# A change to a kernel

A Trainium2 kernel in raw Bass. Each change is traced through the code before it is run; then its result is given, and at the end why.

## The inputs

From the reference program:

~~~python
D_MODEL = 1024
BATCH = 1
SEQ = 2048
DEPTH = 1
MIX_WIDTH = D_MODEL
RET_WIDTH = MIX_WIDTH // 2
CONV_WIDTH = MIX_WIDTH - RET_WIDTH
RET_HEADS = 4
RET_HEAD_DIM = RET_WIDTH // RET_HEADS
CHUNK = 128
CONV_KERNEL = 31
MEM_LEN = 256
XATTN_HEADS = 4
XATTN_HEAD_DIM = D_MODEL // XATTN_HEADS
D_FF = 4 * D_MODEL
ROPE_THETA = 10000.0
EPS = 1e-6
IN_COLS = 4 * RET_WIDTH + 2 * CONV_WIDTH
kernel_name = "hybrid_retention_conformer_xattn_block"
_drawn_inputs = setup_inputs
def setup_inputs(seed: int = 0) -> dict:
    key = jax.random.key(seed)
    ks = jax.random.split(key, 24)
    f32 = jnp.float32
    def nrm(k, shape, scale):
        return jax.random.normal(k, shape, f32) * scale
    def gain(k, shape):
        return 1.0 + 0.05 * jax.random.normal(k, shape, f32)
    g0 = 1.0 - 2.0 ** (-5.0 - np.arange(RET_HEADS, dtype=np.float32))
    base_logit = jnp.asarray(np.log(g0) - np.log1p(-g0), f32)
    return {
        "x": jax.random.normal(ks[0], (BATCH, SEQ, D_MODEL), f32),
        "mem": jax.random.normal(ks[1], (BATCH, MEM_LEN, D_MODEL), f32),
        "positions": jnp.broadcast_to(jnp.arange(SEQ, dtype=jnp.int32), (BATCH, SEQ)),
        "mix_norm_w": gain(ks[2], (DEPTH, D_MODEL)),
        "w_in": nrm(ks[3], (DEPTH, D_MODEL, IN_COLS), D_MODEL ** -0.5),
        "ret_decay_f": base_logit[None] + 0.1 * jax.random.normal(ks[4], (DEPTH, RET_HEADS), f32),
        "ret_decay_b": base_logit[None] + 0.1 * jax.random.normal(ks[5], (DEPTH, RET_HEADS), f32),
        "ret_gn_w": gain(ks[6], (DEPTH, RET_WIDTH)),
        "ret_gn_b": nrm(ks[7], (DEPTH, RET_WIDTH), 0.02),
        "conv_w": nrm(ks[8], (DEPTH, CONV_KERNEL, 1, CONV_WIDTH), CONV_KERNEL ** -0.5),
        "conv_b": nrm(ks[9], (DEPTH, CONV_WIDTH), 0.02),
        "conv_ln_w": gain(ks[10], (DEPTH, CONV_WIDTH)),
        "conv_ln_b": nrm(ks[11], (DEPTH, CONV_WIDTH), 0.02),
        "w_out": nrm(ks[12], (DEPTH, MIX_WIDTH, D_MODEL), MIX_WIDTH ** -0.5),
        "xattn_norm_w": gain(ks[13], (DEPTH, D_MODEL)),
        "mem_norm_w": gain(ks[14], (DEPTH, D_MODEL)),
        "w_xq": nrm(ks[15], (DEPTH, D_MODEL, D_MODEL), D_MODEL ** -0.5),
        "w_xkv": nrm(ks[16], (DEPTH, D_MODEL, 2 * D_MODEL), D_MODEL ** -0.5),
        "w_xo": nrm(ks[17], (DEPTH, D_MODEL, D_MODEL), D_MODEL ** -0.5),
        "mlp_norm_w": gain(ks[18], (DEPTH, D_MODEL)),
        "w_ff1": nrm(ks[19], (DEPTH, D_MODEL, D_FF), D_MODEL ** -0.5),
        "w_ff2": nrm(ks[20], (DEPTH, D_FF, D_MODEL), D_FF ** -0.5),
        "final_norm_w": gain(ks[21], (D_MODEL,)),
    }
def setup_inputs(seed=0):
    import zlib
    import numpy as np
    out = dict(_drawn_inputs(seed))
    spreads = {}
    factors = {'ret_gn_w': 2.829,
     'ret_gn_b': 7.245,
     'conv_b': 3.812,
     'conv_ln_b': 6.903,
     'xattn_norm_w': 8.0,
     'mem_norm_w': 8.0,
     'mlp_norm_w': 6.601}
    for name, (base, spread) in spreads.items():
        noise = np.random.default_rng([zlib.crc32(name.encode()), seed]).standard_normal(out[name].shape)
        drawn = base * np.exp(spread * noise) if base else spread * noise
        out[name] = __import__('jax').numpy.asarray(drawn.astype(out[name].dtype))
    for name, factor in factors.items():
        out[name] = (out[name] * factor).astype(out[name].dtype)
    return out
~~~

## The kernel

This version passes the check below. Parts that the changes do not touch are left out, as marked.

~~~python
from contextlib import ExitStack
import numpy as np
import concourse.bass as bass
from concourse import mybir
F32 = mybir.dt.float32
F32R = mybir.dt.float32r
I32 = mybir.dt.int32
ALU = mybir.AluOpType
ACT = mybir.ActivationFunctionType
AX = mybir.AxisListType
P = 128
ROPE_THETA = 10000.0
EPS = 1e-6
MAGIC = 1.5 * 2.0 ** 23
TWO_PI_PARTS = (6.28125, 0.0019340515136718750, 1.2556440196931362e-06)
def build(nc, x, mem, positions, mix_norm_w, w_in, ret_decay_f, ret_decay_b, ret_gn_w, ret_gn_b,
          conv_w, conv_b, conv_ln_w, conv_ln_b, w_out, xattn_norm_w, mem_norm_w,
          w_xq, w_xkv, w_xo, mlp_norm_w, w_ff1, w_ff2, final_norm_w, rope_freq, out):
    S, D = x.shape[1], x.shape[2]
    M = mem.shape[1]
    KT = D // P
    NC = 512
    NS = S // NC
    HALF = S // 2
    NH = HALF // NC
    R = ret_gn_w.shape[1]
    CW = conv_b.shape[1]
    CT = CW // P
    TAPS = conv_w.shape[1]
    PAD = TAPS // 2
    HEADS = ret_decay_f.shape[1]
    HD = R // HEADS
    CH = S // P
# ... lines 34 to 37 left out
    KSCALE = float(HD) ** -0.5
    XSCALE = float(XHD) ** -0.5
# ... lines 40 to 59 left out
    xT_d = nc.dram_tensor("xT_d", [KT, P, NS, NC], F32).ap()
    proj_d = nc.dram_tensor("proj_d", [16, P, S], F32).ap()
    conv_d = nc.dram_tensor("conv_d", [CT, P, S], F32).ap()
# ... lines 63 to 68 stand in the diff
            return es.enter_context(nc.semaphore(name))
        def alloc(stack, name, shape, dt):
            return stack.enter_context(nc.sbuf_tensor(name, shape, dt))
        wraw = alloc(es, "wraw", [P, 2, KT, P], F32)
        whi = alloc(es, "whi", [P, 2, KT, P], F32R)
        wlo = alloc(es, "wlo", [P, 2, KT, P], F32R)
        ident = alloc(es, "ident", [P, P], F32)
        mean_mat = alloc(es, "mean_mat", [P, P], F32)
# ... lines 77 to 82 stand in the diff
        ps = es.enter_context(nc.psum_tensor("ps", [P, 8, NC], F32))
        with ExitStack() as s1:
            xhi = alloc(s1, "xhi", [P, KT, NS, NC], F32R)
            xlo = alloc(s1, "xlo", [P, KT, NS, NC], F32R)
# ... lines 87 to 90 left out
            with ExitStack() as s0:
# ... lines 92 to 96 left out
                ssqm = alloc(s0, "ssqm", [P, M], F32)
                vrow, trow = xf[:, 0, 0:P], xf[:, 1, 0:P]
            upad = alloc(s1, "upad", [P, S + 2 * PAD], F32)
            acc = alloc(s1, "acc", [P, S], F32)
# ... lines 101 to 106 stand in the diff
            qb_, qsb, kb_, ksb, vb, gb = (b2(n) for n in ("q_in", "q_sw", "k_in", "k_sw", "v_in", "g_in"))
            q_rot_b, k_rot_b, q_f, q_b = (b2(n) for n in ("q_rot", "k_rot", "q_f", "q_b"))
            cos_t, sin_t = b2("cos_t"), b2("sin_t")
# ... lines 110 to 127 stand in the diff
            ahi, alo, bhi, blo = (b3(n, (P, KT, NH, NC), F32R) for n in ("ahi", "alo", "bhi", "blo"))
            res = b3("res", (P, KT, NH, NC))
# ... lines 130 to 140 left out
        consts = sem("consts")
        vec_in, vec_mm, vec_ok = sem("vec_in"), sem("vec_mm"), sem("vec_ok")
# ... lines 143 to 146 left out
        mm_done = sem("mm_done")
        bank_free = sem("bank_free")
        x_in = [sem("x_in0"), sem("x_in1")]
# ... lines 150 to 167 left out
        def end_phase(eng, n):
            leave_phase(eng)
# ... lines 170 to 177 stand in the diff
        v2 = sem("v2")
# ... lines 179 to 188 stand in the diff
        hi_done, lo_done, z_up = sem("hi_done"), sem("lo_done"), sem("z_up")
# ... lines 190 to 192 left out
        sc_mm, mx_done, nb_done, p_exp, ri_done, p_nrm = (sem(n) for n in ("sc_mm", "mx_done", "nb_done", "p_exp", "ri_done", "p_nrm"))
# ... lines 194 to 228 stand in the diff
            with sp.Fori(0, HEADS) as c:
                for b, (kind, col, _) in enumerate(PROJ):
                    if kind == "K":
                        src = w_xkv[0, :, bass.ds((2 * c + col) * P, P)]
                    elif kind == "V":
                        src = w_xkv[0, :, bass.ds((KT + 2 * c + col) * P, P)]
                    else:
# ... lines 236 to 245 stand in the diff
                    sp.wait_ge(q_rot, h)
# ... lines 247 to 252 stand in the diff
                sp.dma_start(ksb[0:H2, :], proj_d[4 + h, H2:P]).then_inc(l_ks, 16)
                sp.dma_start(ksb[H2:P, :], proj_d[4 + h, 0:H2]).then_inc(l_ks, 16)
                if h:
                    sp.wait_ge(vt_mm, 4 * h)
# ... lines 257 to 282 stand in the diff
                J = J_HALF0 + J_PER_HALF * h
                with sp.Fori(0, KT // 2) as i:
                    for s in range(2):
                        load_weights(J + 2 * i + s, s, w_out[0, :, bass.ds((2 * i + s) * P, P)])
# ... lines 287 to 302 left out
        def _(pool):
            pool.memset(ident[:, :], 0.0).then_inc(consts, 1)
# ... lines 305 to 311 stand in the diff
            pool.wait_ge(vec_ok, 2)
            with pool.Fori(0, NS) as n:
                for k in range(KT):
# ... lines 315 to 317 left out
                    pool.tensor_tensor(xf[:, k % 2, :], xhi[:, k, n, :], xlo[:, k, n, :], ALU.add).then_inc(xf_done, 1)
# ... lines 319 to 337 left out
            pool.iota(io_t[:, 0, :], pattern=[[1, P]], base=0, channel_multiplier=-1,
                      allow_small_or_imprecise_dtypes=True).then_inc(iot, 1)
            pool.iota(io_s[:, 0, :], pattern=[[1, P]], base=1, channel_multiplier=0,
                      allow_small_or_imprecise_dtypes=True).then_inc(iot, 1)
            pool.iota(io_s[:, 1, :], pattern=[[-1, P]], base=P, channel_multiplier=0,
                      allow_small_or_imprecise_dtypes=True).then_inc(iot, 1)
            pool.iota(io_c[:, 0:1], pattern=[[1, 1]], base=P - 1, channel_multiplier=-1,
# ... lines 345 to 362 stand in the diff
                G = G_HALF0 + G_PER_HALF * h
# ... lines 364 to 387 left out
        def _(pe):
            def gemm(bank, slot, hi, lo, n, before=None):
                o = ps[:, bank, 0:n]
                for k in range(KT):
# ... lines 392 to 395 left out
                    last = nc.tensor.matmul(o, wlo[:, slot, k, :], hi(k), start=False, stop=(k == KT - 1))
# ... lines 397 to 403 stand in the diff
                         ident[0:TAPS * CT, 0:TAPS * CT]).then_inc(vec_mm, 1)
            with pe.Fori(0, NS) as n:
                for k in range(KT):
                    if k % 4 == 0:
                        pe.wait_ge(x_in[k // 4], 16 * n + 16)
# ... lines 409 to 428 left out
            with pe.Fori(0, HEADS) as c:
                for b, (kind, col, groups) in enumerate(PROJ):
# ... lines 431 to 438 left out
                    if b >= 2 and PROJ[b - 1][0] == "V":
# ... lines 440 to 442 left out
                        for t in range(2):
                            last = pe.transpose(ps[:, 6 + r, t * P:(t + 1) * P], kz[:, r, t * P:(t + 1) * P], ident[:, :])
                        last.then_inc(vt_mm0, 1)
# ... lines 446 to 459 stand in the diff
                        last = pe.transpose(ps[:, 4 + i, c * P:(c + 1) * P], vb[:, cc * P:(cc + 1) * P], ident[:, :])
                    last.then_inc(vt_mm, 1)
# ... lines 462 to 484 left out
                for i in range(4):
                    pe.wait_ge(s_ev, 4 * h + i + 1)
                    for c in range(4):
# ... lines 488 to 491 left out
                        last = pe.matmul(o, st_b[:, cc, :], q_b[:, cc * P:(cc + 1) * P], start=False, stop=True)
                    last.then_inc(y_mm, 1)
# ... lines 494 to 514 stand in the diff
                if first is not None:
                    first()
                for n in range(NH):
                    pe.matmul(ps[:, 4 + n, :], mean_mat[:, :], ssq[:, n, :], start=True, stop=True).then_inc(n_mm, 1)
            with pe.Fori(0, 2) as h:
# ... lines 520 to 587 left out
                for n in range(NH):
                    pe.wait_ge(f_cp, 16 * h + 8 * n)
                    for k in range(KT):
                        pe.wait_ge(zf, 16 * h + 8 * n + k + 1)
                        for t in range(4):
                            last = pe.transpose(ps[:, 2 * t + k // 4, (k % 4) * P:(k % 4 + 1) * P],
                                                z[:, k % 2, t * P:(t + 1) * P], ident[:, :])
# ... lines 595 to 606 stand in the diff
            for k in range(KT):
                g = G_MEM + k
                act.wait_ge(mm_done, g + 1)
                act.activation(mhi[:, k, :], ps[:, k % 4, 0:M], ACT.Copy).then_inc(hi0, 1)
                act.wait_ge(ssq_done, g + 1)
                act.activation(sq0[:, k % 2, 0:M], ps[:, k % 4, 0:M], ACT.Square).then_inc(sq0_done, 1)
# ... lines 613 to 618 left out
            with act.Fori(0, HEADS) as c:
# ... lines 620 to 634 left out
                def store_kv(slot, order):
# ... lines 636 to 641 stand in the diff
                high(1, 0)
# ... lines 643 to 653 left out
                act.wait_ge(conv_step, TAPS * c + TAPS)
                act.dma_start(conv_d[c], acc[:, :]).then_inc(acc_st, 16)
            for n in range(NS):
# ... lines 657 to 681 stand in the diff
                    act.wait_ge(kt_mm, 4 * h + i + 1)
                    act.activation(k_tok[:, 4 * i:4 * i + 4, :].rearrange("p c d -> p (c d)"), ps[:, i, :], ACT.Copy).then_inc(kt_ev, 1)
                act.wait_ge(y_mm, 4 * h)
                for i in range(4):
# ... lines 686 to 692 stand in the diff
                for i in range(4):
                    act.wait_ge(y_mm, 4 * h + i + 1)
# ... lines 695 to 712 stand in the diff
                H = H_PER_HALF * h
                Q = Q_PER_HALF * h
                act.wait_ge(zf, 16 * h)
                act.wait_ge(mm_done, G)
# ... lines 717 to 804 left out
        def _(dve):
# ... lines 806 to 834 left out
            with dve.Fori(0, HEADS) as c:
# ... lines 836 to 848 left out
                def tap(t):
# ... lines 850 to 855 left out
                    else:
                        ins = dve.scalar_tensor_tensor(out=acc[:, :], in0=src, scalar=taps[:, bass.ds(CT * t + c, 1)],
                                                       in1=acc[:, :], op0=ALU.mult, op1=ALU.add)
                    ins.then_inc(conv_step, 1)
                dve.wait_ge(conv_step, TAPS * c)
# ... lines 861 to 866 stand in the diff
                for n in range(NS):
                    dve.wait_ge(sig_done, 4 * c + n + 1)
                    u = upad[:, PAD + n * NC:PAD + (n + 1) * NC]
# ... lines 870 to 874 left out
                for stage, b in enumerate((4, 6, 8, 9)):
                    for n in range(NS):
# ... lines 877 to 890 left out
                        if stage == 2 and n == 0:
# ... lines 892 to 947 stand in the diff
                dve.wait_ge(vt_ev, 4 * h + 4)
                dve.wait_ge(kvb_mm, 4 * h)
                dve.tensor_scalar(v_f[:, :, :], v_tok[:, :, :], zeta[:, 0, bass.ds(h, 1)], None, ALU.mult).then_inc(v2, 1)
                dve.tensor_scalar(v_b[:, :, :], v_tok[:, :, :], zeta[:, 1, bass.ds(h, 1)], None, ALU.mult).then_inc(v2, 1)
# ... lines 952 to 959 left out
                for m in range(CH - 1):
# ... lines 961 to 964 left out
                    dve.scalar_tensor_tensor(out=st_b[:, c - 1, :], in0=st_b[:, c, :], scalar=gch[:, 1, bass.ds(h, 1)],
                                             in1=ps[:, 4 + c // 4, (c % 4) * P:(c % 4 + 1) * P],
                                             op0=ALU.mult, op1=ALU.add).then_inc(b_scan, 1)
                for i in range(4):
                    dve.wait_ge(s_mm, 4 * h + i + 1)
# ... lines 970 to 996 stand in the diff
                rotate(h + 1)
# ... lines 998 to 1023 stand in the diff
            with dve.Fori(0, 2) as h:
# ... lines 1025 to 1150 left out
    args.append(nc.dram_tensor("rope_freq", (2 * half, 1), F32, kind="ExternalInput").ap())
# ... lines 1152 to 1155 left out
~~~

## The check

Each version is built for the chip and then run in the instruction-level simulator with its race detector on. The run must end, and the outputs must be finite and agree with the reference within bounds. A version can fail by a data race, a semaphore race, a deadlock, NaN or inf, wrong values, a read of memory that it has not written, or a refusal by the build. The simulator fills memory that was never written with NaN and refuses most reads of bytes that still belong to an earlier tile.

## Change 1, to the kernel above

~~~diff
--- before.py
+++ after.py
@@ -63,6 +63,7 @@
     y_d = nc.dram_tensor("y_d", [KT, P, S], F32).ap()
     k_d = nc.dram_tensor("k_d", [KT, P, 2, M], F32).ap()
     v_d = nc.dram_tensor("v_d", [KT, P, 2, M], F32).ap()
+    tab_d = nc.dram_tensor("tab_d", [2, P, S], F32).ap()
     es = ExitStack()
     with es:
         def sem(name):
@@ -77,6 +78,8 @@
         vec = alloc(es, "vec", [P, 60], F32)
         taps = alloc(es, "taps", [P, TAPS * CT], F32)
         eps = alloc(es, "eps", [P, 1], F32)
+        sel = alloc(es, "sel", [P, P], F32)
+        freq = alloc(es, "freq", [P, 1], F32)
         half_pi = alloc(es, "half_pi", [P, 1], F32)
         junk = alloc(es, "junk", [P, 8], F32)
         V_MIX, V_MEM, V_XN, V_MLP, V_FIN, V_CB, V_LNW, V_LNB, V_GNW, V_GNB = 0, 8, 16, 24, 32, 40, 44, 48, 52, 56
@@ -101,6 +104,9 @@
             st = alloc(s1, "st", [P, NS, NC], F32)
             kz = alloc(s1, "kz", [P, 4, M], F32)
             khl = alloc(s1, "khl", [P, 4, 2, M], F32R)
+            ang = alloc(s1, "ang", [P, NC], F32)
+            turns = alloc(s1, "turns", [P, NC], F32)
+            pos_i = alloc(s1, "pos_i", [P, NC], I32)
         with ExitStack() as s2:
             def b2(name, shape=(P, S), dt=F32):
                 return alloc(s2, name, list(shape), dt)
@@ -110,18 +116,21 @@
             k_tok, v_tok, v_f, v_b = (b2(n, (P, CH, P)) for n in ("k_tok", "v_tok", "v_f", "v_b"))
             st_f, st_b = b2("st_f", (P, CH, P)), b2("st_b", (P, CH, P))
             sT = b2("sT", (P, CH, P))
-            y_b, w1, sg = (b2(n, (P, NS, NC)) for n in ("y_b", "w1", "sg"))
+            y_b, sg = (b2(n, (P, NS, NC)) for n in ("y_b", "sg"))
+            w1 = b2("w1", (P, 2, NC))
             dmask = b2("dmask", (P, HEADS, P))
             xi_f, xi_b = b2("xi_f", (P, HEADS, P)), b2("xi_b", (P, HEADS, P))
-            io_t = b2("io_t", (P, 3, P))
             io_s = b2("io_s", (P, 2, P))
             io_c = b2("io_c", (P, 2))
             dec = b2("dec", (P, 2, HEADS))
             lg = b2("lg", (P, 6, 2, HEADS))
             zeta = b2("zeta", (P, 2, HEADS))
             gch = b2("gch", (P, 2, HEADS))
-            freq = b2("freq", (P, 1))
-            pos_i = b2("pos_i", (P, S), I32)
+            rec = b2("rec", (P, NC))
+            cv = b2("cv", (P, CT, NC))
+            cv_w = b2("cv_w", (P, 2, NC))
+            io_t = cv_w[:, 0, 0:3 * P].rearrange("p (a k) -> p a k", a=3)
+            cv_r = b2("cv_r", (P, NC))
         with ExitStack() as s3:
             def b3(name, shape, dt=F32):
                 return alloc(s3, name, list(shape), dt)
@@ -170,8 +179,9 @@
             eng.wait_ge(phase, 5 * n)
         block = es.enter_context(nc.Block())
         l_q, l_qs, l_k, l_ks, l_v, l_g = (sem(n) for n in ("l_q", "l_qs", "l_k", "l_ks", "l_v", "l_g"))
-        tab_in, tab, iot = sem("tab_in"), sem("tab"), sem("iot")
-        tab_act, tab_ok = sem("tab_act"), sem("tab_ok")
+        tab_in, tab, tab_sin, tab_st = (sem(n) for n in ("tab_in", "tab", "tab_sin", "tab_st"))
+        dec_in, iot, dec_dve, dec_act = (sem(n) for n in ("dec_in", "iot", "dec_dve", "dec_act"))
+        l_tab, dpos, dlin = sem("l_tab"), sem("dpos"), sem("dlin")
         p_qs, p_ks, p_qf = sem("p_qs"), sem("p_ks"), sem("p_qf")
         r_q, r_k, q_rot, k_rot = sem("r_q"), sem("r_k"), sem("q_rotd"), sem("k_rotd")
         kt_mm, vt_mm, kt_ev, vt_ev = sem("kt_mm"), sem("vt_mm"), sem("kt_ev"), sem("vt_ev")
@@ -179,10 +189,10 @@
         kvf_mm, kvb_mm, f_scan, b_scan = sem("kvf_mm"), sem("kvb_mm"), sem("f_scan"), sem("b_scan")
         s_mm, s_ev, y_mm, y_ev = sem("s_mm"), sem("s_ev"), sem("y_mm"), sem("y_ev")
         me_mm, cen, sqd, va_mm, std = sem("me_mm"), sem("cen"), sem("sqd"), sem("va_mm"), sem("std")
-        sgd, nrm, y_st = sem("sgd"), sem("nrm"), sem("y_st")
-        c_in = [sem("c_in0"), sem("c_in1")]
-        c_me, c_cen, c_sq, c_va, c_std, c_nrm, c_sig = (sem(n) for n in ("c_me", "c_cen", "c_sq", "c_va", "c_std", "c_nrm", "c_sig"))
-        c_st = [sem("c_st0"), sem("c_st1")]
+        rc, bc_mm, y_mul, y_aff, y_out = (sem(n) for n in ("rc", "bc_mm", "y_mul", "y_aff", "y_out"))
+        sgd, gate, y_st = sem("sgd"), sem("gate"), sem("y_st")
+        c_in, c_me, c_cen, c_sq, c_va, c_std, c_rc, c_mul, c_aff, c_sig, c_out, c_st = (
+            sem(n) for n in ("c_in", "c_me", "c_cen", "c_sq", "c_va", "c_std", "c_rc", "c_mul", "c_aff", "c_sig", "c_out", "c_st"))
         y_in = [sem(f"y_in{k}") for k in range(KT)]
         r_in = [sem(f"r_in{k}") for k in range(KT)]
         ysp_hi, ysp_lo = sem("ysp_hi"), sem("ysp_lo")
@@ -194,35 +204,20 @@
         pt_mm, pt_hi, pt_lo, o_hi = (sem(n) for n in ("pt_mm", "pt_hi", "pt_lo", "o_hi"))
         zf, f_tr, f_cp = sem("zf"), sem("f_tr"), sem("f_cp")
         f_st = [sem("f_st0"), sem("f_st1")]
-        def store_conv(sp, n):
-            buf = (qb_, kb_)[n % 2]
-            sp.wait_ge(c_nrm, 7 * (n + 1))
-            sp.dma_start(y_d[HEADS:HEADS + CT, :, n * NC:(n + 1) * NC].rearrange("c p n -> p c n"),
-                         buf[:, :].rearrange("p (c n) -> p c n", c=CT)).then_inc(c_st[n % 2], 16)
         @block.sync
         def _(sp):
             def load_weights(j, slot, src):
                 sp.wait_ge(w_ready, j + 1)
                 sp.dma_start(wraw[:, slot, :, :], src.rearrange("(k p) m -> p k m", p=P)).then_inc(w_full[slot], 16)
             xr = x.rearrange("b (n s p) d -> n p (b s) d", s=4, p=P)
-            at = 0
-            for v in (mix_norm_w, mem_norm_w, xattn_norm_w, mlp_norm_w, final_norm_w.rearrange("(a n) -> a n", a=1),
-                      conv_b, conv_ln_w, conv_ln_b, ret_gn_w, ret_gn_b):
-                n = v.shape[1] // P
-                sp.dma_start(vrow[at:at + n, :], v.rearrange("a (k p) -> (a k) p", p=P)).then_inc(vec_in, 16)
-                at += n
-            sp.dma_start(trow[0:TAPS * CT, :], conv_w.rearrange("a t b (c p) -> (a t b c) p", p=P)).then_inc(vec_in, 16)
             for s in range(2):
                 sp.dma_start(xt[:, s, :, :], xr[0, :, :, s * (D // 2):(s + 1) * (D // 2)]).then_inc(x_in[s], 16)
             sp.dma_start(memt[:, :, :], mem.rearrange("b (s p) d -> p (b s) d", p=P)).then_inc(mem_in, 16)
-            for n in range(NS):
+            sp.dma_start(freq[:, :], rope_freq).then_inc(tab_in, 16)
+            with sp.Fori(0, NS) as n:
                 for k in range(KT):
                     sp.wait_ge(xf_done, KT * n + k + 1)
                     sp.dma_start(xT_d[k, :, n, :], xf[:, k % 2, :]).then_inc(xf_st[k % 2], 16)
-                    if k % 4 == 3 and n + 1 < NS:
-                        s = k // 4
-                        sp.wait_ge(mm_done, KT * n + k + 1)
-                        sp.dma_start(xt[:, s, :, :], xr[n + 1, :, :, s * (D // 2):(s + 1) * (D // 2)]).then_inc(x_in[s], 16)
             for s in range(2):
                 sp.wait_ge(xf_st[s], 16 * NS * KT // 2)
             leave_phase(sp)
@@ -236,10 +231,8 @@
                         src = w_in[0, :, bass.ds((c + col) * P, P)]
                     load_weights(BP * c + b, b % 2, src)
             end_phase(sp, 2)
-            sp.dma_start(pos_i[:, :], positions[0:1, :].to_broadcast([P, S])).then_inc(tab_in, 16)
-            sp.dma_start(freq[:, :], rope_freq).then_inc(tab_in, 16)
-            sp.dma_start(dec[:, 0, :], ret_decay_f[0:1, :].to_broadcast([P, HEADS])).then_inc(tab_in, 16)
-            sp.dma_start(dec[:, 1, :], ret_decay_b[0:1, :].to_broadcast([P, HEADS])).then_inc(tab_in, 16)
+            sp.dma_start(dec[:, 0, :], ret_decay_f[0:1, :].to_broadcast([P, HEADS])).then_inc(dec_in, 16)
+            sp.dma_start(dec[:, 1, :], ret_decay_b[0:1, :].to_broadcast([P, HEADS])).then_inc(dec_in, 16)
             H2 = P // 2
             def load_head(h):
                 if h:
@@ -247,6 +240,9 @@
                 sp.dma_start(qb_[:, :], proj_d[h]).then_inc(l_q, 16)
                 sp.dma_start(qsb[0:H2, :], proj_d[h, H2:P]).then_inc(l_qs, 16)
                 sp.dma_start(qsb[H2:P, :], proj_d[h, 0:H2]).then_inc(l_qs, 16)
+                if h == 0:
+                    sp.dma_start(sin_t[:, :], tab_d[0]).then_inc(l_tab, 16)
+                    sp.dma_start(cos_t[:, :], tab_d[1]).then_inc(l_tab, 16)
                 if h:
                     sp.wait_ge(k_rot, h)
                 sp.dma_start(kb_[:, :], proj_d[4 + h]).then_inc(l_k, 16)
@@ -257,26 +253,22 @@
                 sp.dma_start(vb[:, :], proj_d[8 + h]).then_inc(l_v, 16)
             load_head(0)
             sp.dma_start(gb[:, :], proj_d[12]).then_inc(l_g, 16)
+            def conv_chunk(d, n):
+                return d[:, :, n * NC:(n + 1) * NC].rearrange("c p n -> p c n")
+            sp.dma_start(cv[:, :, :], conv_chunk(conv_d, 0)).then_inc(c_in, 16)
             for h in range(HEADS):
                 if h + 1 < HEADS:
                     load_head(h + 1)
-                sp.wait_ge(nrm, 20 * (h + 1))
+                    sp.wait_ge(gate, 4 * (h + 1))
+                    sp.dma_start(gb[:, :], proj_d[12 + h + 1]).then_inc(l_g, 16)
+                sp.wait_ge(y_out, 4 * (h + 1))
                 sp.dma_start(y_d[h], y_b[:, :, :].rearrange("p a b -> p (a b)")).then_inc(y_st, 16)
+                sp.wait_ge(c_out, CT * (h + 1))
+                sp.dma_start(conv_chunk(y_d[HEADS:HEADS + CT], h), cv[:, :, :]).then_inc(c_st, 16)
                 if h + 1 < HEADS:
-                    sp.dma_start(gb[:, :], proj_d[12 + h + 1]).then_inc(l_g, 16)
-            for n in range(NS):
-                buf = (qb_, kb_)[n % 2]
-                if n < 2:
-                    sp.wait_ge((q_rot, k_rot)[n], HEADS)
-                else:
-                    sp.wait_ge(c_st[n % 2], 16)
-                sp.dma_start(buf[:, :].rearrange("p (c n) -> p c n", c=CT),
-                             conv_d[:, :, n * NC:(n + 1) * NC].rearrange("c p n -> p c n")).then_inc(c_in[n % 2], 16)
-                if n >= 1:
-                    store_conv(sp, n - 1)
-            store_conv(sp, NS - 1)
-            for s in range(2):
-                sp.wait_ge(c_st[s], 32)
+                    sp.wait_ge(c_st, 16 * (h + 1))
+                    sp.dma_start(cv[:, :, :], conv_chunk(conv_d, h + 1)).then_inc(c_in, 16)
+            sp.wait_ge(c_st, 16 * HEADS)
             sp.wait_ge(y_st, 16 * HEADS)
             end_phase(sp, 3)
             with sp.Fori(0, 2) as h:
@@ -305,7 +297,11 @@
             pool.memset(mean_mat[:, :], 1.0 / P).then_inc(consts, 1)
             pool.memset(eps[:, :], EPS).then_inc(consts, 1)
             pool.memset(half_pi[:, :], float(np.pi / 2)).then_inc(consts, 1)
-            pool.wait_ge(consts, 4)
+            pool.memset(sel[:, :], 0.0).then_inc(consts, 1)
+            pool.wait_ge(consts, 5)
+            for i in range(4):
+                pool.memset(sel[32 * i:32 * i + 1, :], 1.0).then_inc(consts, 1)
+            pool.wait_ge(consts, 9)
             pool.affine_select(out=ident[:, :], in_=ident[:, :], compare_op=ALU.not_equal, fill=1.0,
                                base=0, pattern=[[-1, P]], channel_multiplier=1).then_inc(consts, 1)
             pool.memset(junk[:, 2:3], 0.0).then_inc(w_ready, 2)
@@ -345,18 +341,38 @@
                       allow_small_or_imprecise_dtypes=True).then_inc(iot, 1)
             pool.iota(io_c[:, 1:2], pattern=[[1, 1]], base=0, channel_multiplier=1,
                       allow_small_or_imprecise_dtypes=True).then_inc(iot, 1)
-            pool.wait_ge(tab_ok, 2)
-            with pool.Fori(0, HEADS) as h:
+            pool.wait_ge(dec_act, 2 + 4 * HEADS)
+            pool.wait_ge(l_tab, 32)
+            def swapped(h):
                 pool.wait_ge(l_qs, 32 * h + 32)
                 pool.tensor_tensor(qsb[:, :], qsb[:, :], sin_t[:, :], ALU.mult).then_inc(p_qs, 1)
                 pool.wait_ge(l_ks, 32 * h + 32)
                 pool.tensor_tensor(ksb[:, :], ksb[:, :], sin_t[:, :], ALU.mult).then_inc(p_ks, 1)
+            def decayed_q(h):
                 pool.wait_ge(q_rot, h + 1)
                 pool.wait_ge(y_mm, 4 * h)
                 for dst, xi in ((q_f, xi_f), (q_b, xi_b)):
                     pool.tensor_tensor(dst[:, :].rearrange("p (c q) -> p c q", q=P),
                                        q_rot_b[:, :].rearrange("p (c q) -> p c q", q=P),
-                                       xi[:, h, :].unsqueeze(1).to_broadcast([P, CH, P]), ALU.mult).then_inc(p_qf, 1)
+                                       xi[:, bass.ds(h, 1), :].to_broadcast([P, CH, P]), ALU.mult).then_inc(p_qf, 1)
+                for i in range(4):
+                    pool.wait_ge(sgd, 4 * h + i + 1)
+                    pool.tensor_tensor(sg[:, i, :], gb[:, i * NC:(i + 1) * NC], sg[:, i, :], ALU.mult).then_inc(gate, 1)
+            def gated(h):
+                for i in range(4):
+                    pool.wait_ge(gate, 4 * h + i + 1)
+                    pool.wait_ge(y_aff, 4 * h + i + 1)
+                    pool.tensor_tensor(y_b[:, i, :], y_b[:, i, :], sg[:, i, :], ALU.mult).then_inc(y_out, 1)
+                for c in range(CT):
+                    pool.wait_ge(c_sig, CT * h + c + 1)
+                    pool.tensor_tensor(cv[:, c, :], cv[:, c, :], cv_w[:, c % 2, :], ALU.mult).then_inc(c_out, 1)
+            swapped(0)
+            with pool.Fori(0, HEADS - 1) as h:
+                decayed_q(h)
+                swapped(h + 1)
+                gated(h)
+            decayed_q(HEADS - 1)
+            gated(HEADS - 1)
             end_phase(pool, 3)
             with pool.Fori(0, 2) as h:
                 J = J_HALF0 + J_PER_HALF * h
@@ -397,7 +413,7 @@
                 last.then_inc(mm_done, 1)
             def bank_ready(g):
                 pe.wait_ge(bank_free, g + 1)
-            pe.wait_ge(consts, 5)
+            pe.wait_ge(consts, 10)
             pe.wait_ge(vec_in, 16 * 11)
             pe.transpose(ps[:, 4, 0:60], vrow[0:60, :], ident[0:60, 0:60]).then_inc(vec_mm, 1)
             pe.transpose(ps[:, 5, 0:TAPS * CT], trow[0:TAPS * CT, :],
@@ -446,14 +462,14 @@
             end_phase(pe, 2)
             with pe.Fori(0, HEADS) as h:
                 pe.wait_ge(k_rot, h + 1)
-                pe.wait_ge(cen, 4 * h)
+                pe.wait_ge(c_std, h)
                 for i in range(4):
                     for c in range(4):
                         cc = 4 * i + c
                         last = pe.transpose(ps[:, i, c * P:(c + 1) * P], k_rot_b[:, cc * P:(cc + 1) * P], ident[:, :])
                     last.then_inc(kt_mm, 1)
                 pe.wait_ge(l_v, 16 * h + 16)
-                pe.wait_ge(std, 4 * h)
+                pe.wait_ge(y_mul, 4 * h)
                 for i in range(4):
                     for c in range(4):
                         cc = 4 * i + c
@@ -494,21 +510,20 @@
                 for i in range(4):
                     pe.wait_ge(y_ev, 4 * h + i + 1)
                     pe.matmul(ps[:, i, :], mean_mat[:, :], y_b[:, i, :], start=True, stop=True).then_inc(me_mm, 1)
+                pe.wait_ge(c_in, 16 * h + 16)
+                pe.wait_ge(cen, 4 * h + 4)
+                for c in range(CT):
+                    last = pe.matmul(ps[:, 0, :], mean_mat[:, :], cv[:, c, :], start=(c == 0), stop=(c == CT - 1))
+                last.then_inc(c_me, 1)
                 for i in range(4):
                     pe.wait_ge(sqd, 4 * h + i + 1)
-                    pe.matmul(ps[:, 4 + i, :], mean_mat[:, :], w1[:, i, :], start=True, stop=True).then_inc(va_mm, 1)
-            pe.wait_ge(cen, 4 * HEADS)
-            pe.wait_ge(std, 4 * HEADS)
-            for n in range(NS):
-                buf, sqb = ((qb_, qsb), (kb_, ksb))[n % 2]
-                pe.wait_ge(c_in[n % 2], 16 * (n // 2) + 16)
+                    pe.matmul(ps[32 * i:32 * i + 32, 4, :], mean_mat[:, 0:32], w1[:, i % 2, :], start=True, stop=True).then_inc(va_mm, 1)
                 for c in range(CT):
-                    last = pe.matmul(ps[:, n, :], mean_mat[:, :], buf[:, c * NC:(c + 1) * NC], start=(c == 0), stop=(c == CT - 1))
-                last.then_inc(c_me, 1)
-                pe.wait_ge(c_sq, n + 1)
-                for c in range(CT):
-                    last = pe.matmul(ps[:, 4 + n, :], mean_mat[:, :], sqb[:, c * NC:(c + 1) * NC], start=(c == 0), stop=(c == CT - 1))
-                last.then_inc(c_va, 1)
+                    pe.wait_ge(c_sq, CT * h + c + 1)
+                    pe.matmul(ps[:, 1, :], mean_mat[:, :], cv_w[:, c % 2, :], start=(c == 0), stop=(c == CT - 1)).then_inc(c_va, 1)
+                pe.wait_ge(rc, h + 1)
+                for i in range(4):
+                    pe.matmul(ps[:, 4 + i, :], sel[32 * i:32 * i + 32, :], rec[32 * i:32 * i + 32, :], start=True, stop=True).then_inc(bc_mm, 1)
             end_phase(pe, 3)
             def stats(h, count, first):
                 pe.wait_ge(ss_done, 2 + count)
@@ -595,12 +610,23 @@
                         last.then_inc(f_tr, 1)
         @block.scalar
         def _(act):
-            act.wait_ge(consts, 5)
+            at = 0
+            for v in (mix_norm_w, mem_norm_w, xattn_norm_w, mlp_norm_w, final_norm_w.rearrange("(a n) -> a n", a=1),
+                      conv_b, conv_ln_w, conv_ln_b, ret_gn_w, ret_gn_b):
+                n = v.shape[1] // P
+                act.dma_start(vrow[at:at + n, :], v.rearrange("a (k p) -> (a k) p", p=P)).then_inc(vec_in, 16)
+                at += n
+            act.dma_start(trow[0:TAPS * CT, :], conv_w.rearrange("a t b (c p) -> (a t b c) p", p=P)).then_inc(vec_in, 16)
+            act.wait_ge(consts, 10)
             act.activation(junk[:, 0:1], eps[:, :], ACT.Copy).then_inc(p_exp, 2)
-            with act.Fori(0, NS) as n:
+            xr = x.rearrange("b (n s p) d -> n p (b s) d", s=4, p=P)
+            for n in range(NS):
                 for k in range(KT):
                     g = KT * n + k
                     act.wait_ge(mm_done, g + 1)
+                    if k % 4 == 3 and n + 1 < NS:
+                        s = k // 4
+                        act.dma_start(xt[:, s, :, :], xr[n + 1, :, :, s * (D // 2):(s + 1) * (D // 2)]).then_inc(x_in[s], 16)
                     act.activation(xhi[:, k, n, :], ps[:, k % 4, :], ACT.Copy).then_inc(hi0, 1)
                     act.wait_ge(ssq_done, g + 1)
                     act.activation(sq0[:, k % 2, :], ps[:, k % 4, :], ACT.Square).then_inc(sq0_done, 1)
@@ -636,6 +662,14 @@
                     act.wait_ge(kv_lo, 4 * c + order + 1)
                     dst = (v_d if slot < 2 else k_d)[2 * c + slot % 2]
                     act.dma_start(dst, khl[:, slot, :, :].bitcast(F32)).then_inc(kv_st[slot], 16)
+                act.wait_ge(tab_st, 32 * c)
+                act.dma_start(pos_i[:, :], positions[0:1, bass.ds(c * NC, NC)].to_broadcast([P, NC])).then_inc(tab_in, 16)
+                act.wait_ge(tab, 9 * c + 9)
+                act.activation(ang[:, :], ang[:, :], ACT.Sin).then_inc(tab_sin, 1)
+                act.activation(turns[:, :], turns[:, :], ACT.Sin, bias=half_pi[:, :], scale=-1.0).then_inc(tab_sin, 1)
+                act.wait_ge(tab_sin, 2 * c + 2)
+                act.dma_start(tab_d[0, :, bass.ds(c * NC, NC)], ang[:, :]).then_inc(tab_st, 16)
+                act.dma_start(tab_d[1, :, bass.ds(c * NC, NC)], turns[:, :]).then_inc(tab_st, 16)
                 for n in range(NS):
                     released(act, G + CUM[2] + n)
                     act.activation(st[:, n, :], st[:, n, :], ACT.Sigmoid).then_inc(sig_done, 1)
@@ -657,25 +691,22 @@
                 act.wait_ge(st_st[n], 16 * 4 * HEADS)
                 act.wait_ge(kv_st[n], 16 * HEADS)
             act.wait_ge(acc_st, 16 * HEADS)
+            act.wait_ge(tab_st, 32 * HEADS)
             end_phase(act, 2)
-            act.wait_ge(tab, 3)
-            act.activation(lg[:, 1], lg[:, 0], ACT.Exp, scale=-1.0).then_inc(tab_act, 1)
-            act.wait_ge(tab, 4)
-            act.activation(lg[:, 3], lg[:, 2], ACT.Ln).then_inc(tab_act, 1)
-            act.wait_ge(tab, 11)
+            act.wait_ge(dec_dve, 3)
+            act.activation(lg[:, 1], lg[:, 0], ACT.Exp, scale=-1.0).then_inc(dec_act, 1)
+            act.wait_ge(dec_dve, 4)
+            act.activation(lg[:, 3], lg[:, 2], ACT.Ln).then_inc(dec_act, 1)
+            act.wait_ge(dec_dve, 11)
             act.wait_ge(iot, 5)
             for h in range(HEADS):
                 for d, xi in ((0, xi_f), (1, xi_b)):
                     s = lg[:, 5, d, h:h + 1]
-                    act.activation(xi[:, h, :], io_s[:, d, :], ACT.Exp, scale=s).then_inc(tab_act, 1)
-                    act.activation(zeta[:, d, h:h + 1], io_c[:, d:d + 1], ACT.Exp, scale=s).then_inc(tab_act, 1)
-            act.activation(gch[:, :, :], lg[:, 5], ACT.Exp, scale=float(P)).then_inc(tab_act, 1)
-            act.wait_ge(tab, 12)
-            act.wait_ge(tab, 12 + HEADS)
-            act.activation(dmask[:, :, :], dmask[:, :, :], ACT.Exp).then_inc(tab_act, 1)
-            act.wait_ge(tab, 21 + HEADS)
-            act.activation(sin_t[:, :], q_rot_b[:, :], ACT.Sin).then_inc(tab_ok, 1)
-            act.activation(cos_t[:, :], k_rot_b[:, :], ACT.Sin, bias=half_pi[:, :], scale=-1.0).then_inc(tab_ok, 1)
+                    act.activation(xi[:, h, :], io_s[:, d, :], ACT.Exp, scale=s).then_inc(dec_act, 1)
+                    act.activation(zeta[:, d, h:h + 1], io_c[:, d:d + 1], ACT.Exp, scale=s).then_inc(dec_act, 1)
+            act.activation(gch[:, :, :], lg[:, 5], ACT.Exp, scale=float(P)).then_inc(dec_act, 1)
+            act.wait_ge(dec_dve, 12 + HEADS)
+            act.activation(dmask[:, :, :], dmask[:, :, :], ACT.Exp).then_inc(dec_act, 1)
             with act.Fori(0, HEADS) as h:
                 act.wait_ge(kvb_mm, 4 * h)
                 for i in range(4):
@@ -686,7 +717,7 @@
                     act.wait_ge(vt_mm, 4 * h + i + 1)
                     act.activation(v_tok[:, 4 * i:4 * i + 4, :].rearrange("p c d -> p (c d)"), ps[:, 4 + i, :], ACT.Copy).then_inc(vt_ev, 1)
                 act.wait_ge(l_g, 16 * h + 16)
-                act.wait_ge(nrm, 20 * h)
+                act.wait_ge(y_out, 4 * h)
                 for i in range(4):
                     act.activation(sg[:, i, :], gb[:, i * NC:(i + 1) * NC], ACT.Sigmoid).then_inc(sgd, 1)
                 act.wait_ge(y_st, 16 * h)
@@ -695,18 +726,24 @@
                     act.activation(y_b[:, i, :], ps[:, 4 + i, :], ACT.Copy).then_inc(y_ev, 1)
                 for i in range(4):
                     act.wait_ge(cen, 4 * h + i + 1)
-                    act.activation(w1[:, i, :], y_b[:, i, :], ACT.Square).then_inc(sqd, 1)
-                for i in range(4):
-                    act.wait_ge(va_mm, 4 * h + i + 1)
-                    act.activation(w1[:, i, :], ps[:, 4 + i, :], ACT.Sqrt, bias=eps[:, :]).then_inc(std, 1)
-            for n in range(NS):
-                buf, sqb = ((qb_, qsb), (kb_, ksb))[n % 2]
-                act.wait_ge(c_cen, n + 1)
-                act.activation(sqb[:, :], buf[:, :], ACT.Square).then_inc(c_sq, 1)
-                act.wait_ge(c_va, n + 1)
-                act.activation(w1[:, n, :], ps[:, 4 + n, :], ACT.Sqrt, bias=eps[:, :], scale=P / CW).then_inc(c_std, 1)
-                act.wait_ge(c_nrm, 7 * n + 6)
-                act.activation(sqb[:, :], buf[:, :], ACT.Sigmoid).then_inc(c_sig, 1)
+                    if i >= 2:
+                        act.wait_ge(va_mm, 4 * h + i - 1)
+                    act.activation(w1[:, i % 2, :], y_b[:, i, :], ACT.Square).then_inc(sqd, 1)
+                for c in range(CT):
+                    act.wait_ge(c_cen, CT * h + c + 1)
+                    if c >= 2:
+                        act.wait_ge(c_va, CT * h + c - 1)
+                    act.activation(cv_w[:, c % 2, :], cv[:, c, :], ACT.Square).then_inc(c_sq, 1)
+                    if c == 1:
+                        act.wait_ge(va_mm, 4 * h + 4)
+                        act.activation(rec[:, :], ps[:, 4, :], ACT.Sqrt, bias=eps[:, :]).then_inc(std, 1)
+                act.wait_ge(c_va, CT * h + CT)
+                act.activation(cv_r[:, :], ps[:, 1, :], ACT.Sqrt, bias=eps[:, :], scale=P / CW).then_inc(c_std, 1)
+                for c in range(CT):
+                    act.wait_ge(c_aff, CT * h + c + 1)
+                    if c >= 2:
+                        act.wait_ge(c_out, CT * h + c - 1)
+                    act.activation(cv_w[:, c % 2, :], cv[:, c, :], ACT.Sigmoid).then_inc(c_sig, 1)
             end_phase(act, 3)
             with act.Fori(0, 2) as h:
                 G = G_HALF0 + G_PER_HALF * h
@@ -861,6 +898,20 @@
                 for n in range(NS):
                     evac(0, n, upad[:, PAD + n * NC:PAD + (n + 1) * NC])
                 evac_kv(1, 0)
+                def turn(m, ins):
+                    ins.then_inc(tab, 1)
+                    dve.wait_ge(tab, 9 * c + m + 1)
+                dve.wait_ge(tab_in, 16 * c + 32)
+                turn(0, dve.tensor_copy(ang[:, :], pos_i[:, :]))
+                turn(1, dve.tensor_scalar(ang[:, :], ang[:, :], freq[:, 0:1], None, ALU.mult))
+                turn(2, dve.tensor_scalar(turns[:, :], ang[:, :], float(1 / (2 * np.pi)), MAGIC, ALU.mult, ALU.add))
+                turn(3, dve.tensor_scalar(turns[:, :], turns[:, :], -MAGIC, None, ALU.add))
+                for m, part in enumerate(TWO_PI_PARTS):
+                    turn(4 + m, dve.scalar_tensor_tensor(out=ang[:, :], in0=turns[:, :], scalar=-part, in1=ang[:, :],
+                                                         op0=ALU.mult, op1=ALU.add))
+                turn(7, dve.tensor_scalar(ang[:, :], ang[:, :], 3.1415925, -3.1415925, ALU.min, ALU.max))
+                turn(8, dve.scalar_tensor_tensor(out=turns[:, :], in0=ang[:, :], scalar=-1.0, in1=ang[:, :],
+                                                 op0=ALU.mult, op1=ALU.max))
                 for n in range(NS):
                     dve.wait_ge(st_st[n], 64 * c)
                     evac(2, n, st[:, n, :])
@@ -892,56 +943,44 @@
                             low(3, 3)
             end_phase(dve, 2)
             def step(ins, n):
-                ins.then_inc(tab, 1)
-                dve.wait_ge(tab, n)
+                ins.then_inc(dec_dve, 1)
+                dve.wait_ge(dec_dve, n)
             step(dve.memset(st_f[:, 0, :], 0.0), 1)
-            dve.wait_ge(tab_in, 64)
+            dve.wait_ge(dec_in, 32)
             step(dve.memset(st_b[:, CH - 1, :], 0.0), 2)
             step(dve.scalar_tensor_tensor(out=lg[:, 0], in0=dec[:, :, :], scalar=-1.0, in1=dec[:, :, :],
                                           op0=ALU.mult, op1=ALU.max), 3)
-            dve.wait_ge(tab_act, 1)
+            dve.wait_ge(dec_act, 1)
             step(dve.tensor_scalar(lg[:, 2], lg[:, 1], 1.0, None, ALU.add), 4)
             step(dve.tensor_scalar(lg[:, 4], lg[:, 2], -1.0, None, ALU.add), 5)
             step(dve.tensor_tensor(lg[:, 4], lg[:, 1], lg[:, 4], ALU.subtract), 6)
             step(dve.reciprocal(lg[:, 5], lg[:, 2]), 7)
             step(dve.tensor_tensor(lg[:, 4], lg[:, 4], lg[:, 5], ALU.mult), 8)
-            dve.wait_ge(tab_act, 2)
+            dve.wait_ge(dec_act, 2)
             step(dve.tensor_tensor(lg[:, 4], lg[:, 4], lg[:, 3], ALU.add), 9)
             step(dve.tensor_scalar(lg[:, 5], dec[:, :, :], 0.0, None, ALU.min), 10)
             step(dve.tensor_tensor(lg[:, 5], lg[:, 5], lg[:, 4], ALU.subtract), 11)
             dve.wait_ge(iot, 5)
-            dve.tensor_scalar(io_t[:, 1, :], io_t[:, 0, :], 0.0, None, ALU.max).then_inc(r_q, 1)
-            dve.wait_ge(r_q, 1)
+            dve.tensor_scalar(io_t[:, 1, :], io_t[:, 0, :], 0.0, None, ALU.max).then_inc(dpos, 1)
+            dve.wait_ge(dpos, 1)
             step(dve.tensor_scalar(io_t[:, 2, :], io_t[:, 0, :], 0.0, -1.0, ALU.min, ALU.mult), 12)
             for h in range(HEADS):
-                dve.tensor_scalar(dmask[:, h, :], io_t[:, 1, :], lg[:, 5, 0, h:h + 1], None, ALU.mult).then_inc(r_k, 1)
-                dve.wait_ge(r_k, h + 1)
+                dve.tensor_scalar(dmask[:, h, :], io_t[:, 1, :], lg[:, 5, 0, h:h + 1], None, ALU.mult).then_inc(dlin, 1)
+                dve.wait_ge(dlin, h + 1)
                 step(dve.scalar_tensor_tensor(out=dmask[:, h, :], in0=io_t[:, 2, :], scalar=lg[:, 5, 1, h:h + 1],
                                               in1=dmask[:, h, :], op0=ALU.mult, op1=ALU.add), 13 + h)
-            n0 = 12 + HEADS
-            ang, turns = q_rot_b, k_rot_b
-            step(dve.tensor_copy(ang[:, :], pos_i[:, :]), n0 + 1)
-            step(dve.tensor_scalar(ang[:, :], ang[:, :], freq[:, 0:1], None, ALU.mult), n0 + 2)
-            step(dve.tensor_scalar(turns[:, :], ang[:, :], float(1 / (2 * np.pi)), MAGIC, ALU.mult, ALU.add), n0 + 3)
-            step(dve.tensor_scalar(turns[:, :], turns[:, :], -MAGIC, None, ALU.add), n0 + 4)
-            for m, part in enumerate(TWO_PI_PARTS):
-                step(dve.scalar_tensor_tensor(out=ang[:, :], in0=turns[:, :], scalar=-part, in1=ang[:, :],
-                                              op0=ALU.mult, op1=ALU.add), n0 + 5 + m)
-            step(dve.tensor_scalar(ang[:, :], ang[:, :], 3.1415925, -3.1415925, ALU.min, ALU.max), n0 + 8)
-            step(dve.scalar_tensor_tensor(out=turns[:, :], in0=ang[:, :], scalar=-1.0, in1=ang[:, :],
-                                          op0=ALU.mult, op1=ALU.max), n0 + 9)
-            dve.wait_ge(tab_act, 2 + 4 * HEADS + 2)
-            step(dve.tensor_scalar(dmask[:, :, :], dmask[:, :, :], KSCALE, None, ALU.mult), n0 + 10)
-            step(dve.tensor_scalar(zeta[:, :, :], zeta[:, :, :], KSCALE, None, ALU.mult), n0 + 11)
-            dve.wait_ge(tab_ok, 2)
+            dve.wait_ge(dec_act, 2 + 4 * HEADS + 2)
+            step(dve.tensor_scalar(dmask[:, :, :], dmask[:, :, :], KSCALE, None, ALU.mult), 13 + HEADS)
+            step(dve.tensor_scalar(zeta[:, :, :], zeta[:, :, :], KSCALE, None, ALU.mult), 14 + HEADS)
+            dve.wait_ge(l_tab, 32)
             def rotate(h):
                 dve.wait_ge(s_mm, 4 * h)
                 dve.wait_ge(p_qf, 2 * h)
-                for raw, sw, dst, ld, p, r, done, base in ((qb_, qsb, q_rot_b, l_q, p_qs, r_q, q_rot, 1),
-                                                           (kb_, ksb, k_rot_b, l_k, p_ks, r_k, k_rot, HEADS)):
+                for raw, sw, dst, ld, p, r, done in ((qb_, qsb, q_rot_b, l_q, p_qs, r_q, q_rot),
+                                                     (kb_, ksb, k_rot_b, l_k, p_ks, r_k, k_rot)):
                     dve.wait_ge(ld, 16 * h + 16)
                     dve.tensor_tensor(raw[:, :], raw[:, :], cos_t[:, :], ALU.mult).then_inc(r, 1)
-                    dve.wait_ge(r, base + h + 1)
+                    dve.wait_ge(r, h + 1)
                     dve.wait_ge(p, h + 1)
                     dve.tensor_tensor(dst[:, :], raw[:, :], sw[:, :], ALU.add).then_inc(done, 1)
             def core(h):
@@ -970,27 +1009,31 @@
                     dve.tensor_tensor(sT[:, 4 * i:4 * i + 4, :], ps[:, i, :].rearrange("p (c q) -> p c q", c=4),
                                       dmask[:, h, :].unsqueeze(1).to_broadcast([P, 4, P]), ALU.mult).then_inc(s_ev, 1)
             def norm(h):
-                B = 20 * h
                 for i in range(4):
                     dve.wait_ge(me_mm, 4 * h + i + 1)
                     dve.tensor_tensor(y_b[:, i, :], y_b[:, i, :], ps[:, i, :], ALU.subtract).then_inc(cen, 1)
-                for i in range(4):
-                    dve.wait_ge(sgd, 4 * h + i + 1)
-                    g = gb[:, i * NC:(i + 1) * NC]
-                    dve.tensor_tensor(sg[:, i, :], g, sg[:, i, :], ALU.mult).then_inc(nrm, 1)
-                for i in range(4):
-                    dve.wait_ge(std, 4 * h + i + 1)
-                    dve.reciprocal(w1[:, i, :], w1[:, i, :]).then_inc(nrm, 1)
-                for i in range(4):
-                    dve.wait_ge(nrm, B + 5 + i)
-                    dve.tensor_tensor(y_b[:, i, :], y_b[:, i, :], w1[:, i, :], ALU.mult).then_inc(nrm, 1)
-                for i in range(4):
-                    dve.wait_ge(nrm, B + 9 + i)
+                dve.wait_ge(c_me, h + 1)
+                for c in range(CT):
+                    dve.scalar_tensor_tensor(out=cv[:, c, :], in0=ps[:, 0, :], scalar=-float(P) / CW, in1=cv[:, c, :],
+                                             op0=ALU.mult, op1=ALU.add).then_inc(c_cen, 1)
+                dve.wait_ge(std, h + 1)
+                dve.reciprocal(rec[:, :], rec[:, :]).then_inc(rc, 1)
+                dve.wait_ge(c_std, h + 1)
+                dve.reciprocal(cv_r[:, :], cv_r[:, :]).then_inc(c_rc, 1)
+                for i in range(4):
+                    dve.wait_ge(bc_mm, 4 * h + i + 1)
+                    dve.tensor_tensor(y_b[:, i, :], y_b[:, i, :], ps[:, 4 + i, :], ALU.mult).then_inc(y_mul, 1)
+                dve.wait_ge(c_rc, h + 1)
+                for c in range(CT):
+                    dve.tensor_tensor(cv[:, c, :], cv[:, c, :], cv_r[:, :], ALU.mult).then_inc(c_mul, 1)
+                for i in range(4):
+                    dve.wait_ge(y_mul, 4 * h + i + 1)
                     dve.tensor_scalar(y_b[:, i, :], y_b[:, i, :], vec[:, bass.ds(V_GNW + h, 1)], vec[:, bass.ds(V_GNB + h, 1)],
-                                      ALU.mult, ALU.add).then_inc(nrm, 1)
-                for i in range(4):
-                    dve.wait_ge(nrm, B + 13 + i)
-                    dve.tensor_tensor(y_b[:, i, :], y_b[:, i, :], sg[:, i, :], ALU.mult).then_inc(nrm, 1)
+                                      ALU.mult, ALU.add).then_inc(y_aff, 1)
+                for c in range(CT):
+                    dve.wait_ge(c_mul, CT * h + c + 1)
+                    dve.tensor_scalar(cv[:, c, :], cv[:, c, :], vec[:, V_LNW + c:V_LNW + c + 1], vec[:, V_LNB + c:V_LNB + c + 1],
+                                      ALU.mult, ALU.add).then_inc(c_aff, 1)
             rotate(0)
             with dve.Fori(0, HEADS - 1) as h:
                 core(h)
@@ -998,26 +1041,6 @@
                 norm(h)
             core(HEADS - 1)
             norm(HEADS - 1)
-            for n in range(NS):
-                buf, sqb = ((qb_, qsb), (kb_, ksb))[n % 2]
-                B = 7 * n
-                b4 = buf[:, :].rearrange("p (c n) -> p c n", c=CT)
-                dve.wait_ge(c_me, n + 1)
-                for c in range(CT):
-                    o = buf[:, c * NC:(c + 1) * NC]
-                    ins = dve.scalar_tensor_tensor(out=o, in0=ps[:, n, :], scalar=-float(P) / CW, in1=o, op0=ALU.mult, op1=ALU.add)
-                ins.then_inc(c_cen, 1)
-                dve.wait_ge(c_std, n + 1)
-                dve.reciprocal(w1[:, n, :], w1[:, n, :]).then_inc(c_nrm, 1)
-                dve.wait_ge(c_nrm, B + 1)
-                dve.tensor_tensor(b4, b4, w1[:, n, :].unsqueeze(1).to_broadcast([P, CT, NC]), ALU.mult).then_inc(c_nrm, 1)
-                dve.wait_ge(c_nrm, B + 2)
-                for c in range(CT):
-                    dve.tensor_scalar(b4[:, c, :], b4[:, c, :], vec[:, V_LNW + c:V_LNW + c + 1], vec[:, V_LNB + c:V_LNB + c + 1],
-                                      ALU.mult, ALU.add).then_inc(c_nrm, 1)
-                dve.wait_ge(c_sig, n + 1)
-                dve.wait_ge(c_nrm, B + 6)
-                dve.tensor_tensor(buf[:, :], buf[:, :], sqb[:, :], ALU.mult).then_inc(c_nrm, 1)
             end_phase(dve, 3)
             dve.memset(junk[:, 4:5], 0.0).then_inc(ss_done, 2)
             dve.memset(junk[:, 5:6], 0.0).then_inc(pt_lo, 2)
~~~

### Trace

1. Hunks in order.
 - `tab_d` in DRAM; `sel`, `freq` in `es`; `ang`, `turns`, `pos_i` (2 KiB each) in s1.
 - s2: `w1` shrinks to two slots; `rec`, `cv`, `cv_w`, `cv_r` are new; `io_t` becomes a view of `cv_w[:, 0]`; `freq` and the large `pos_i` leave.
 - Semaphores for tables, decays, norm and conv are replaced.
 - SP: vector loads and later `xt` loads leave; `freq` moves early; tables reload in phase 3; `cv` load and store enter the head loop.
 - Pool: `sel` is built, `consts` reaches 10; rope products, gates and final products run per head.
 - PE: variances share bank 4 by quadrants, conv uses banks 0 and 1, `sel` broadcasts into banks 4–7.
 - ACT: vector loads, unrolled x loop, rope sines in phase 2, conv activations per head.
 - DVE: rope angles in phase 2, `norm(h)` also handles conv chunk h.

2. Start. `consts`: five memsets give 5, four `sel` rows give 9, the affine_select gives 10. Pool waits at 5 before overwriting rows of `sel`. PE and ACT wait for 10, so `sel` is complete. The 11 vector DMAs still total 176 on `vec_in`. `xt` half s reloads after `mm_done` 8n+k+1 with k=3 or 7, the last transpose reading that half; n=0, 1, 2 issue and n=3 does not. PE's `x_in` wait of 16n+16 matches. Closed.

3. Rope tables. `tab_in` at c=0 needs 32: `freq` plus the position chunk, both in full. At c=1 the chunk is issued only after `tab_st` 32, so 48 is unambiguous; c=3 needs 80. Nine turns per c match `9 * c + 9`. ACT's sines add 2, and it waits `2 * c + 2` before storing. DVE rewrites `ang` after the new `tab_in`, itself after the old stores. Could ACT wait for angles while DVE waits for ACT? DVE comes to the turns after `evac_kv(1, 0)`; ACT's next old action, Sigmoid, already needed a bank that DVE releases later than that. ACT drains `tab_st` 128 before `end_phase(act, 2)`, so the phase-3 reload sees finished data.

4. Does the first `pos_i` DMA overwrite a live s0 buffer? `pos_i` sits after `khl`, about 36984+4096 bytes past s0's start. This stays a small doubt.

5. Space in s2, in bytes: twelve S-wide buffers 98304; `k_tok` to `sT` 57344; `y_b`, `sg` 16384; `w1` 4096; masks and `io_s` 7168; small ones 296; new four 16384. That is 199976. `es` gives 24576 for weights plus 2316, so 26892. The sum is 226868 against 229376 active. The earlier total is about 223796, so a 16 KiB carveout cannot be in force for the passing code. It fits the active size, leaving 2508 bytes.

6. Decays. `dec_dve` goes 1..12, then 13..16 in the head loop, then 17 and 18; ACT's `12 + HEADS` is 16. `dec_act` is 2, 18 after four heads, 19 for `gch`, 20 for the mask; DVE waits 20 and Pool waits 18, which covers all of `xi_f` and `xi_b`. `io_t` shares bytes with `cv_w[:, 0]`: ACT passed `dec_dve` 16, after the last `io_t` read, before any Square.

7. PSUM banks, h=0. Mean matmuls use 0–3. `c_me` into bank 0 follows `cen` 4. Bank 4 receives four writes at partitions 0, 32, 64, 96, after every `y_ev`. The Trainium skill's PSUM page makes the start flag clear a bank by written quadrants, so these do not clear one another. ACT reads bank 4 after `va_mm` 4; the broadcasts into it wait for `rc`, behind `std`. The TensorE page allows row tiles at 0/32/64/96; the four row tiles go to four separate banks, so the same-bank row-tile hazard does not arise. `sel` has a one only in row 32i, and each finite `rec` row holds that chunk's deviation reciprocal: values are right.

8. Next head's banks. Banks 0–3 wait `c_std` h, which follows `c_va`, all `c_sq`, all `c_cen` and all `cen`, so both readers are done. Banks 4–7 wait `y_mul` 4h, the last reads of the broadcasts. h=1 needs 1 and 4; h=3 needs 3 and 12. Closed.

9. Slots. `w1`: i=2 waits `va_mm` 4h+1, i=3 waits 4h+2. Squares in `cv_w`: c=2 waits `c_va` 4h+1. Sigmoids start after `c_va` 4h+4; c=2 waits `c_out` 4h+1. The next head's first Square follows `c_cen`, then `c_in`, then `c_st`, then `c_out` 4h+4. `cv_r` is rewritten after ACT has seen every `c_aff`, each behind its `c_mul`. `rec` is rewritten after a later `va_mm`, behind the broadcasts and `y_mul`.

10. In-place data. The subtraction on `cv` follows `c_me`; the multiply follows `c_rc`, behind the squares; the affine waits `c_mul`; Pool's product follows `c_sig`. `y_b` likewise passes `sqd`, `va_mm`, `rc`, `bc_mm`, `y_mul`, `y_aff`, `y_out`, and is overwritten only past `y_st`. `gb` reloads after `gate`, whose product is behind both readers; `sg` waits `y_out`.

11. Cycle over heads? Pool does `decayed_q(0)`, `swapped(1)`, `gated(0)`. `swapped(1)` needs SP's loads, behind `q_rot` 1, `k_rot` 1, `vt_mm` 4. DVE's `rotate(1)` needs that product before `norm(0)`, and Pool issues it before waiting `y_aff`. SP issues gates for head 1 after `gate` 4, before `y_out` 4. In h=1 `gate` 8 needs `l_g` 32, already issued. The last trip loads no next head; `c_st` ends at 64. No cycle.

12. Operands: `xi[:, bass.ds(h, 1), :]` is [P,1,P] broadcast to 16 chunks. Pool touches only SBUF; DVE takes at most one PSUM tensor.

13. Forecast: no printed line yields a failure. The riskiest new access is bank 4's sharing among variance, ACT's read and broadcasts, closed by `pe.wait_ge(rc, h + 1)`. Remaining doubt rests on the tight s2 space and the unseen boundary before `pos_i`.

Verdict before the run: it passes the check (chance of passing: 75 in 100).

### Result

The version passed the check.

## Why change 1 passed

A near version failed with a data race:

~~~text
RaceCondition: Serialization hazard (Pool instruction with Q7 core 0 writing SBUF partitions 32-47 then Pool instruction with Q7 core 2 writing SBUF partitions 32-47): the earlier instruction is Pool instruction #11 and engine Pool is only synchronized with Pool instructions through #9 when the current instruction issues; two Q7 cores both reading, or both writing, the same 16 SBUF partitions at the same time can corrupt data and hang the Pool engine (seen on trn2 hardware). Make the Pool engine wait for the earlier instruction's completion before it issues the current one.
Earlier instruction:
[cut]
~~~

From that version to this one:

~~~diff
--- before.py
+++ after.py
@@ -302,4 +302,5 @@
             for i in range(4):
                 pool.memset(sel[32 * i:32 * i + 1, :], 1.0).then_inc(consts, 1)
+            pool.wait_ge(consts, 9)
             pool.affine_select(out=ident[:, :], in_=ident[:, :], compare_op=ALU.not_equal, fill=1.0,
                                base=0, pattern=[[-1, P]], channel_multiplier=1).then_inc(consts, 1)
@@ -343,9 +344,10 @@
             pool.wait_ge(dec_act, 2 + 4 * HEADS)
             pool.wait_ge(l_tab, 32)
-            with pool.Fori(0, HEADS) as h:
+            def swapped(h):
                 pool.wait_ge(l_qs, 32 * h + 32)
                 pool.tensor_tensor(qsb[:, :], qsb[:, :], sin_t[:, :], ALU.mult).then_inc(p_qs, 1)
                 pool.wait_ge(l_ks, 32 * h + 32)
                 pool.tensor_tensor(ksb[:, :], ksb[:, :], sin_t[:, :], ALU.mult).then_inc(p_ks, 1)
+            def decayed_q(h):
                 pool.wait_ge(q_rot, h + 1)
                 pool.wait_ge(y_mm, 4 * h)
@@ -353,8 +355,9 @@
                     pool.tensor_tensor(dst[:, :].rearrange("p (c q) -> p c q", q=P),
                                        q_rot_b[:, :].rearrange("p (c q) -> p c q", q=P),
-                                       xi[:, h, :].unsqueeze(1).to_broadcast([P, CH, P]), ALU.mult).then_inc(p_qf, 1)
+                                       xi[:, bass.ds(h, 1), :].to_broadcast([P, CH, P]), ALU.mult).then_inc(p_qf, 1)
                 for i in range(4):
                     pool.wait_ge(sgd, 4 * h + i + 1)
                     pool.tensor_tensor(sg[:, i, :], gb[:, i * NC:(i + 1) * NC], sg[:, i, :], ALU.mult).then_inc(gate, 1)
+            def gated(h):
                 for i in range(4):
                     pool.wait_ge(gate, 4 * h + i + 1)
@@ -364,4 +367,11 @@
                     pool.wait_ge(c_sig, CT * h + c + 1)
                     pool.tensor_tensor(cv[:, c, :], cv[:, c, :], cv_w[:, c % 2, :], ALU.mult).then_inc(c_out, 1)
+            swapped(0)
+            with pool.Fori(0, HEADS - 1) as h:
+                decayed_q(h)
+                swapped(h + 1)
+                gated(h)
+            decayed_q(HEADS - 1)
+            gated(HEADS - 1)
             end_phase(pool, 3)
             with pool.Fori(0, 2) as h:
~~~

The place most easily broken is Pool's setup. `pool.memset(sel[32 * i:32 * i + 1, :], 1.0)` starts at partition 0, 32, 64 or 96. Q7 cores are counted from an operand's start partition, so core 0 serves each of these rows. The following `affine_select` on `ident[:, :]` starts at 0, so its core 2 serves partitions 32–47. Different tiles do not help: the message's rule is about two cores both writing the same 16 SBUF partitions at the same time. The GPSIMD skill page adds that consecutive Pool instructions are no barrier between cores.

`pool.wait_ge(consts, 9)` keeps it right: five memsets and four rows make 9, so every row write is complete before `affine_select` issues. The near version lacks that line. Its message names core 0, then core 2, writing partitions 32–47, with Pool instruction #11 as the earlier one; likely #11 is the memset of `sel[32:33, :]` and the later one `affine_select`. The earlier `pool.wait_ge(consts, 5)` guards the same hazard between the full `sel` memset and its rows.

On a chip. No chip run of this version is shown, and a pass in the simulator leaves that open.

The trace in hindsight. The forecast was right. Step 11 tested the real ordering risk in the head loop: Pool issues `swapped(h + 1)` before `gated(h)`, which DVE's `rotate(h + 1)` before `norm(h)` needs. The place the near version's run exposes was missed: step 2 counts `consts` to 10 and notes the wait at 5, but never tests the wait at 9 or which cores write which partitions.

One detail of step 11 is false: `vt_mm` 4 gates only the `vb` load, not the `qsb` and `ksb` loads that `swapped(1)` needs; its conclusion stands. Step 5's sums recount to 199976, 226868 and 2508. Step 4 rested on left-out lines, and step 3 partly did, on the order of the older ACT and DVE work. The pass settles, for this check, the space doubt and the `pos_i` boundary.

To carry over. When a change adds Pool instructions whose operands start at a partition other than 0, recompute which Q7 core serves which 16 partitions, and check that a completion wait stands between them and neighbouring Pool instructions with another start, even on other tiles.
